# Evacuation and hi/lo split of the transposed merged activations, with SBUF and PSUM placement for the output projection

A Trainium2 kernel in raw Bass, reviewed for correctness before it was run.

## The reference

~~~python
import math
import jax, jax.numpy as jnp
from jax import lax
import numpy as np
D_MODEL = 1024
BATCH = 1
SEQ = 256
DEPTH = 2
CHUNK = 64
HEAD_DIM = 64
SSM_WIDTH = D_MODEL // 4
ATT_WIDTH = (D_MODEL - SSM_WIDTH) // 2
RET_WIDTH = D_MODEL - SSM_WIDTH - ATT_WIDTH
ATT_HEADS = ATT_WIDTH // HEAD_DIM
RET_HEADS = RET_WIDTH // HEAD_DIM
IN_COLS = 3 * ATT_WIDTH + 4 * RET_WIDTH + SSM_WIDTH
ATT_LEFT_CHUNKS = 8
ATT_BAND = (ATT_LEFT_CHUNKS + 1) * CHUNK
REL_CLIP = 256
ROPE_BASE = 10000.0
SSM_GROUP = 16
SSM_GROUPS = SSM_WIDTH // SSM_GROUP
SSM_STATE = 64
PEER_HEADS = 8
PEER_TOPK = 16
PEER_NKEYS = 128
PEER_QDIM = 256
PEER_N = PEER_NKEYS * PEER_NKEYS
PEER_BLOCK = 128
EPS = 1e-6
kernel_name = 'hybrid_streaming_encoder_block'
def _rms(x):
    xf = x.astype(jnp.float32)
    return xf * lax.rsqrt(jnp.mean(xf * xf, axis=-1, keepdims=True) + EPS)
def rms_norm(x, gain):
    return (_rms(x) * gain.astype(jnp.float32)).astype(x.dtype)
def chunk_attention(q, k, v, rel_bias):
    b, l, h, dh = q.shape
    nc = l // CHUNK
    qc = q.reshape(b, nc, CHUNK, h, dh)
    kc = k.reshape(b, nc, CHUNK, h, dh)
    vc = v.reshape(b, nc, CHUNK, h, dh)
    pad = ((0, 0), (ATT_LEFT_CHUNKS, 0), (0, 0), (0, 0), (0, 0))
    kp = jnp.pad(kc, pad)
    vp = jnp.pad(vc, pad)
    kb = jnp.concatenate([kp[:, j:j + nc] for j in range(ATT_LEFT_CHUNKS + 1)], axis=2)
    vb = jnp.concatenate([vp[:, j:j + nc] for j in range(ATT_LEFT_CHUNKS + 1)], axis=2)
    scores = jnp.einsum('bnqhd,bnkhd->bnhqk', qc, kb).astype(jnp.float32) * (dh ** -0.5)
    qpos = jnp.arange(CHUNK) + ATT_LEFT_CHUNKS * CHUNK
    kpos = jnp.arange(ATT_BAND)
    rel = jnp.clip(qpos[:, None] - kpos[None, :], -REL_CLIP, REL_CLIP) + REL_CLIP
    bias = rel_bias.astype(jnp.float32)[:, rel]
    key_chunk = jnp.arange(nc)[:, None] + (kpos // CHUNK)[None, :] - ATT_LEFT_CHUNKS
    valid = (key_chunk >= 0)[None, :, None, None, :]
    scores = jnp.where(valid, scores + bias[None, None], -1e30)
    p = jax.nn.softmax(scores, axis=-1).astype(v.dtype)
    out = jnp.einsum('bnhqk,bnkhd->bnqhd', p, vb)
    return out.reshape(b, l, h * dh)
def rotary(x, pos):
    d = x.shape[-1]
    half = d // 2
    inv = ROPE_BASE ** (-jnp.arange(half, dtype=jnp.float32) / half)
    ang = pos.astype(jnp.float32)[:, None] * inv[None, :]
    cos = jnp.cos(ang)[None, :, None, :]
    sin = jnp.sin(ang)[None, :, None, :]
    xf = x.astype(jnp.float32)
    x1, x2 = xf[..., :half], xf[..., half:]
    return jnp.concatenate([x1 * cos - x2 * sin, x1 * sin + x2 * cos], axis=-1)
def retention(q, k, v, g):
    b, l, h, d = q.shape
    nc = l // CHUNK
    pos = jnp.arange(l)
    qf = rotary(q, pos)
    kf = rotary(k, pos) * (d ** -0.5)
    vf = v.astype(jnp.float32)
    log_g = jnp.log1p(-jnp.power(2.0, -5.0 - jnp.arange(h, dtype=jnp.float32)))
    idx = jnp.arange(CHUNK, dtype=jnp.float32)
    intra_decay = jnp.exp(log_g[:, None, None] * jnp.abs(idx[:, None] - idx[None, :]))
    k_decay = jnp.exp(log_g[:, None] * (CHUNK - 1 - idx)[None, :])
    q_decay = jnp.exp(log_g[:, None] * (idx + 1.0)[None, :])
    chunk_decay = jnp.exp(log_g * CHUNK)[None, :, None, None]
    qc = qf.reshape(b, nc, CHUNK, h, d)
    kc = kf.reshape(b, nc, CHUNK, h, d)
    vc = vf.reshape(b, nc, CHUNK, h, d)
    s = jnp.einsum('bnqhd,bnkhd->bnhqk', qc, kc) * intra_decay
    y_intra = jnp.einsum('bnhqk,bnkhe->bnqhe', s, vc)
    upd = jnp.einsum('bnkhd,bnkhe,hk->nbhde', kc, vc, k_decay)
    def step(state, u):
        return chunk_decay * state + u, state
    _, s_prev = lax.scan(step, jnp.zeros((b, h, d, d), jnp.float32), upd)
    y_cross = jnp.einsum('bnqhd,nbhde,hq->bnqhe', qc, s_prev, q_decay)
    y = y_intra + y_cross
    mu = jnp.mean(y, axis=-1, keepdims=True)
    var = jnp.mean(jnp.square(y - mu), axis=-1, keepdims=True)
    y = (y - mu) * lax.rsqrt(var + EPS)
    y = y.reshape(b, l, h * d) * jax.nn.silu(g.astype(jnp.float32))
    return y.astype(v.dtype)
def s5_ssm(u, lam_re, lam_im, log_dt, b_re, b_im, c_re, c_im, d_skip, w_glu):
    bsz, l, w = u.shape
    uf = u.astype(jnp.float32).reshape(bsz, l, SSM_GROUPS, SSM_GROUP)
    dt = jnp.exp(log_dt.astype(jnp.float32))[:, None]
    lr = lam_re.astype(jnp.float32)
    li = lam_im.astype(jnp.float32)
    mag = jnp.exp(lr * dt)
    ab_re = mag * jnp.cos(li * dt)
    ab_im = mag * jnp.sin(li * dt)
    den = lr * lr + li * li
    nr, ni = ab_re - 1.0, ab_im
    f_re = (nr * lr + ni * li) / den
    f_im = (ni * lr - nr * li) / den
    br, bi = b_re.astype(jnp.float32), b_im.astype(jnp.float32)
    bb_re = f_re[..., None] * br - f_im[..., None] * bi
    bb_im = f_re[..., None] * bi + f_im[..., None] * br
    bu_re = jnp.einsum('gpc,blgc->blgp', bb_re, uf)
    bu_im = jnp.einsum('gpc,blgc->blgp', bb_im, uf)
    a_re = jnp.broadcast_to(ab_re, bu_re.shape)
    a_im = jnp.broadcast_to(ab_im, bu_im.shape)
    def combine(e1, e2):
        ar1, ai1, br1, bi1 = e1
        ar2, ai2, br2, bi2 = e2
        return (ar2 * ar1 - ai2 * ai1,
                ar2 * ai1 + ai2 * ar1,
                ar2 * br1 - ai2 * bi1 + br2,
                ar2 * bi1 + ai2 * br1 + bi2)
    _, _, x_re, x_im = lax.associative_scan(combine, (a_re, a_im, bu_re, bu_im), axis=1)
    y = (jnp.einsum('gcp,blgp->blgc', c_re.astype(jnp.float32), x_re)
         - jnp.einsum('gcp,blgp->blgc', c_im.astype(jnp.float32), x_im)
         + d_skip.astype(jnp.float32).reshape(SSM_GROUPS, SSM_GROUP) * uf)
    y = jax.nn.gelu(y.reshape(bsz, l, w))
    z = y @ w_glu.astype(jnp.float32)
    out = z[..., :w] * jax.nn.sigmoid(z[..., w:])
    return out.astype(u.dtype)
def peer(h, w_q, subkeys, u_tab, v_tab):
    b, l, dm = h.shape
    t = b * l
    hf = h.reshape(t, dm)
    q = (hf @ w_q).astype(jnp.float32).reshape(t, PEER_HEADS, 2, PEER_QDIM // 2)
    s = jnp.einsum('thsd,hskd->thsk', q, subkeys.astype(jnp.float32))
    top_s, top_i = lax.top_k(s, PEER_TOPK)
    cand_s = top_s[:, :, 0, :, None] + top_s[:, :, 1, None, :]
    cand_i = top_i[:, :, 0, :, None] * PEER_NKEYS + top_i[:, :, 1, None, :]
    best_s, best_pos = lax.top_k(cand_s.reshape(t, PEER_HEADS, PEER_TOPK * PEER_TOPK), PEER_TOPK)
    expert = jnp.take_along_axis(cand_i.reshape(t, PEER_HEADS, PEER_TOPK * PEER_TOPK), best_pos, axis=-1)
    gate = jax.nn.softmax(best_s, axis=-1)
    nblk = t // PEER_BLOCK
    def block(args):
        hb, eb, gb = args
        ub = jnp.take(u_tab, eb, axis=0)
        vb = jnp.take(v_tab, eb, axis=0)
        act = jax.nn.gelu(jnp.einsum('thkd,td->thk', ub, hb).astype(jnp.float32))
        return jnp.einsum('thk,thkd->td', (gb * act).astype(vb.dtype), vb)
    out = lax.map(block, (hf.reshape(nblk, PEER_BLOCK, dm),
                          expert.reshape(nblk, PEER_BLOCK, PEER_HEADS, PEER_TOPK),
                          gate.reshape(nblk, PEER_BLOCK, PEER_HEADS, PEER_TOPK)))
    return out.reshape(b, l, dm).astype(h.dtype)
def setup_inputs(seed: int = 0) -> dict:
    key = jax.random.key(seed)
    ks = jax.random.split(key, 26)
    f32 = jnp.float32
    nrm = lambda k, shape, scale: jax.random.normal(k, shape, f32) * scale
    lam_re = -0.5 + nrm(ks[7], (DEPTH, SSM_GROUPS, SSM_STATE), 0.01)
    lam_im = (jnp.pi * jnp.arange(SSM_STATE, dtype=f32))[None, None, :] + nrm(ks[8], (DEPTH, SSM_GROUPS, SSM_STATE), 0.01)
    log_dt = jax.random.uniform(ks[9], (DEPTH, SSM_GROUPS), f32, math.log(1e-3), math.log(1e-1))
    return {
        'x': nrm(ks[0], (BATCH, SEQ, D_MODEL), 1.0),
        'c': nrm(ks[1], (BATCH, D_MODEL), 1.0),
        'w_ada': nrm(ks[2], (DEPTH, D_MODEL, 6 * D_MODEL), 0.5 * D_MODEL ** -0.5),
        'b_ada': nrm(ks[3], (DEPTH, 6 * D_MODEL), 0.02),
        'norm_mix': 1.0 + nrm(ks[4], (DEPTH, D_MODEL), 0.05),
        'norm_ffn': 1.0 + nrm(ks[5], (DEPTH, D_MODEL), 0.05),
        'w_in': nrm(ks[6], (DEPTH, D_MODEL, IN_COLS), D_MODEL ** -0.5),
        'rel_bias': nrm(ks[10], (DEPTH, ATT_HEADS, 2 * REL_CLIP + 1), 0.2),
        'ssm_lambda_re': lam_re,
        'ssm_lambda_im': lam_im,
        'ssm_log_dt': log_dt,
        'ssm_b_re': nrm(ks[11], (DEPTH, SSM_GROUPS, SSM_STATE, SSM_GROUP), (2 * SSM_GROUP) ** -0.5),
        'ssm_b_im': nrm(ks[12], (DEPTH, SSM_GROUPS, SSM_STATE, SSM_GROUP), (2 * SSM_GROUP) ** -0.5),
        'ssm_c_re': nrm(ks[13], (DEPTH, SSM_GROUPS, SSM_GROUP, SSM_STATE), (2 * SSM_STATE) ** -0.5),
        'ssm_c_im': nrm(ks[14], (DEPTH, SSM_GROUPS, SSM_GROUP, SSM_STATE), (2 * SSM_STATE) ** -0.5),
        'ssm_d': nrm(ks[15], (DEPTH, SSM_WIDTH), 1.0),
        'w_glu': nrm(ks[16], (DEPTH, SSM_WIDTH, 2 * SSM_WIDTH), SSM_WIDTH ** -0.5),
        'merge_gain': 1.0 + nrm(ks[17], (DEPTH, D_MODEL), 0.05),
        'w_out': nrm(ks[18], (DEPTH, D_MODEL, D_MODEL), D_MODEL ** -0.5),
        'peer_w_q': nrm(ks[19], (DEPTH, D_MODEL, PEER_HEADS * PEER_QDIM), D_MODEL ** -0.5),
        'peer_subkeys': nrm(ks[20], (DEPTH, PEER_HEADS, 2, PEER_NKEYS, PEER_QDIM // 2), (PEER_QDIM // 2) ** -0.5),
        'peer_u': nrm(ks[21], (DEPTH, PEER_N, D_MODEL), D_MODEL ** -0.5),
        'peer_v': nrm(ks[22], (DEPTH, PEER_N, D_MODEL), 0.5),
        'final_norm': 1.0 + nrm(ks[23], (D_MODEL,), 0.05),
    }
def reference(x, c, w_ada, b_ada, norm_mix, norm_ffn, w_in, rel_bias, ssm_lambda_re, ssm_lambda_im,
              ssm_log_dt, ssm_b_re, ssm_b_im, ssm_c_re, ssm_c_im, ssm_d, w_glu, merge_gain, w_out,
              peer_w_q, peer_subkeys, peer_u, peer_v, final_norm):
    b, l, dm = x.shape
    sizes = [ATT_WIDTH] * 3 + [RET_WIDTH] * 4 + [SSM_WIDTH]
    splits = [int(v) for v in np.cumsum(sizes)[:-1]]
    cond = jax.nn.silu(c)
    for layer in range(DEPTH):
        mod = (cond @ w_ada[layer] + b_ada[layer])[:, None, :]
        sh1, sc1, g1, sh2, sc2, g2 = jnp.split(mod, 6, axis=-1)
        hmix = rms_norm(x, norm_mix[layer]) * (1.0 + sc1) + sh1
        proj = hmix @ w_in[layer]
        qa, ka, va, qr, kr, vr, gr, us = jnp.split(proj, splits, axis=-1)
        hs = lambda t: t.reshape(b, l, -1, HEAD_DIM)
        att = chunk_attention(hs(qa), hs(ka), hs(va), rel_bias[layer])
        ret = retention(hs(qr), hs(kr), hs(vr), gr)
        ssm = s5_ssm(us, ssm_lambda_re[layer], ssm_lambda_im[layer], ssm_log_dt[layer],
                     ssm_b_re[layer], ssm_b_im[layer], ssm_c_re[layer], ssm_c_im[layer],
                     ssm_d[layer], w_glu[layer])
        merged = jnp.concatenate([_rms(att), ret.astype(jnp.float32), _rms(ssm)], axis=-1)
        merged = (merged * merge_gain[layer].astype(jnp.float32)).astype(x.dtype)
        x = x + g1 * (merged @ w_out[layer])
        hffn = rms_norm(x, norm_ffn[layer]) * (1.0 + sc2) + sh2
        x = x + g2 * peer(hffn, peer_w_q[layer], peer_subkeys[layer], peer_u[layer], peer_v[layer])
    return rms_norm(x, final_norm)
_drawn_inputs = setup_inputs
def setup_inputs(seed=0):
    import zlib
    import numpy as np
    out = dict(_drawn_inputs(seed))
    spreads = {}
    factors = {'ssm_lambda_re': 64.0,
     'ssm_lambda_im': 23.27,
     'ssm_log_dt': 24.531,
     'ssm_b_re': 30.712,
     'ssm_b_im': 32.528,
     'ssm_c_re': 30.944,
     'ssm_c_im': 33.032}
    for name, (base, spread) in spreads.items():
        noise = np.random.default_rng([zlib.crc32(name.encode()), seed]).standard_normal(out[name].shape)
        drawn = base * np.exp(spread * noise) if base else spread * noise
        out[name] = __import__('jax').numpy.asarray(drawn.astype(out[name].dtype))
    for name, factor in factors.items():
        out[name] = (out[name] * factor).astype(out[name].dtype)
    return out
~~~

## The kernel before

This version failed with a data race:

~~~text
PsumBankConflict: PSUM bank conflict (core 0): DVE READ(ps) and the earlier Activation READ(ps) both use PSUM bank 0, partitions 0-31, and nothing orders them: the earlier instruction is Activation instruction #81 and engine DVE is only synchronized with Activation instructions through #80. Two engines may not access one 2048-byte PSUM bank within the same 32-partition quadrant at the same time, reads included and whether or not their bytes overlap (here partitions 0-127 on Activation and 0-127 on DVE): the bank is one single-ported RAM per partition and the hardware does not arbitrate. On trn2 the NEFF runs to completion and NRT reports TRAINIUM_NC_ERROR_TYPE_PSUM_COLLISION (NRT_EXEC_COMPLETED_WITH_ERR, code 1004), a colliding read can return corrupted data and a colliding Activation or DVE write is mostly dropped; measured for every pairing of a PE write, an Activation read or write and a DVE read or write in one block, clean across quadrants and across banks. Order the two with a semaphore wait, or put them on different banks. (neuron-cc's scheduler fences such pairs, in a pass concourse does not run; Tile serializes the accesses to each PSUM bank.)
Prior Instruction I-7022 : ACT Activation out=[dt.float32r@merged_T_hi_159_set+256:[[2048, 128], [1, 256]]] in=[dt.float32@ps_set+256:[[4096, 128], [1, 256]], 0, dt.float32@cols_177_set+65:[[196, 128], [1, 1]], 0] func=ActivationFunctionType.Copy  update:S[merged_T_hi_done]++1
[cut]
~~~

Parts that the change does not touch are left out, as marked.

~~~python
import math
from contextlib import ExitStack
import numpy as np
import concourse.bass as bass
from concourse import mybir
F32 = mybir.dt.float32
F32R = mybir.dt.float32r
U32 = mybir.dt.uint32
BF16 = mybir.dt.bfloat16
ALU = mybir.AluOpType
ACT = mybir.ActivationFunctionType
AX = mybir.AxisListType
P = 128
L = 2
D = 1024
T = 256
KT = D // P
TT = T // P
CHUNK = 64
HD = 64
NH = 6
AW = NH * HD
SW = 256
STATES = 64
GCH = 16
ST = 16 * STATES // P
IN_COLS = 3 * AW + 4 * AW + SW
IN_TILES = IN_COLS // P
PH = 8
NK = 128
TOPK = 16
NE = NK
EPS = 1e-6
NEG = -1e30
MT_FIRST, MT_LAST = (0, 1, 2, 6, 7), (3, 4, 5)
MT_AT = dict(zip(MT_FIRST + MT_LAST, (0, 256, 512, 768, 1024, 1536, 1792, 2048)))
LAG = 2
PAIRS = [(0, 2, 16, 0), (2, 4, 8, 32), (4, 8, 4, 48), (8, 16, 1, 64)]
NCAND = 72
TWO_PI_HI = 6.28125
TWO_PI_LO = 2.0 * math.pi - 6.28125
ROUND = 1.5 * 2.0 ** 23
PI = 3.1415925
A_TOP = 11
A_RING = 11
A_GATE = 9
AHEAD = A_TOP + A_GATE
TAIL_RING = 9
NM = NE - AHEAD
AHEAD_TILE = 82
FETCH_TILE = 40
AHEAD_AT = (5, 8, 11, 14)
COND_TILE = 24
ADA_TILE = 26
N_ADA = 40
N_LATER = 96 - N_ADA
C_BADA, C_NMIX, C_NFFN, C_GAIN, C_D, C_LRE, C_LIM, C_LDT = 0, 48, 56, 64, 72, 74, 82, 90
C_ALL = 98
SH1, SC1, G1, SH2, SC2, G2 = range(6)
def trunk(nc, xT, c, cols, fcol, w_ada, w_in, w_out, w_q, w_glu, rel_bias, b_re, b_im, c_re, c_im,
          subkeys, u_tab, v_tab, ident_c, iota_c, decay_c, rope_c, perm_c, mask_c, outT):
    ctx = ExitStack()
    with ctx:
# ... lines 64 to 66 left out
        def sem(name):
            return ctx.enter_context(nc.semaphore(name))
        WT = at("gates_T", 0, [P, NE, T])
        HT = at("h_T", 0, [P, KT, T])
        MERGED = at("merged", 16384, [P, TT, D])
        QA = at("q_att_T", 10240, [P, 2, 3, T])
        KA = at("k_att_T", 2816, [P, 3, T])
        VA = at("v_att", 3584, [P, TT, AW])
        QK = at("qk_ret_T", 4352, [P, 6, T])
        VR = at("v_ret", 5888, [P, TT, AW])
        GR = at("g_ret", 6656, [P, TT, AW])
        UT = at("u_ssm_T", 7424, [P, 2, T])
        SQ = at("squares", 7936, [P, KT, T])
        SAB = at("scores_ab", 7936, [P, NH * (P + T)])
        SA = SAB[:, 0:NH * P].rearrange("p (h t) -> p h t", h=NH)
        SB = SAB[:, NH * P:].rearrange("p (h t) -> p h t", h=NH)
        PT = at("probs_T", 10240, [P, 18, P])
# ... lines 84 to 87 left out
        BIAS = at("rel_bias_rows", 17152, [P, NH, T])
        ROPE = at("rope", 18688, [P, 2, T])
        YSQ = at("y_squares", 19968, [P, 2 * NH, HD])[:, :, :]
        YR = at("y_ret", 19200, [P, TT, AW])
        ROT = at("rotated", 19968, [P, 6, T])
        QM = at("q_ret_masked", 21760, [P, 2, 3, T])
        MT = at("merged_T", 21504, [P, KT, T])
        DIAG = at("rstd_diagonal", 50688, [P, TT, P])
        RS = at("rstd", 53064, [P, TT])
        ADAN = at("next_w_ada_ring", 0, [P, 4, D])
        ADA = at("w_ada_ring", 24576, [P, 8, D])
        QT = at("query_T", 2048, [P, 2, T])
        SUBT = at("subkeys_T", 4096, [P, 16, NK])
        KS = at("key_scores", 6144, [P, TT, 16, NK])
        CAND = at("candidates", 10240, [P, 2, 2, NCAND])
        PICKW = at("picked_keys", 10752, [P, 2, TOPK, TT, P], BF16)
        COUNT = at("rows_passed", 18944, [P, TT * P])
# ... lines 105 to 107 left out
        BEST = at("best", 15872, [P, TT, PH, TOPK])
        POS = at("best_pos", 16128, [P, TT, PH, TOPK], U32)
        PF = at("best_pos_f", 16384, [P, TT, PH, TOPK])
        PM = at("past_64", 16640, [P, TT, PH, TOPK])
        AF = at("pos_a_f", 16896, [P, TT, PH, TOPK])
        BF = at("pos_b_f", 17152, [P, TT, PH, TOPK])
        GATE = at("gates", 17408, [P, TT, P])
        GSUM = at("gate_sum", 18176, [P, TT, PH])
        ACC = at("mixed", 2048, [P, TT, D])
        X = at("x_T", 32768, [P, KT, T])
        UH = at("u_hi", 38912, [P, 2, KT, P], F32R)
        UL = at("u_lo", 40960, [P, 2, KT, P], F32R)
        VH = at("v_hi", 43008, [P, 2, D], F32R)
        VL = at("v_lo", 45056, [P, 2, D], F32R)
        HB = at("h_hi_lo", 47104, [P, 2, KT, T], F32R)
        HH = HB[:, 0, :, :]
        HL = HB[:, 1, :, :]
        TRIG = [[(at("cos_0", 38912, [P, 4, T]), at("sin_0", 39936, [P, 4, T])),
# ... lines 126 to 128 left out
        ZRE = at("z_re", 40960, [P, 4, T])
        ZIM = at("z_im", 41984, [P, 4, T])
        TA = at("tmp_a", 43008, [P, 4, T])
        TB = at("tmp_b", 44032, [P, 4, T])
        CFRE = at("cf_re", 45056, [P, ST, 32])
        CFIM = at("cf_im", 46080, [P, ST, 32])
        BTRE = at("b_re_T", 47104, [P, 2, P])
        BTIM = at("b_im_T", 47360, [P, 2, P])
        WGLU = at("w_glu_sb", 47616, [P, 2, 2 * SW])
        YG = at("y_gelu_T", 48640, [P, 2, T])
        BRAW = at("b_raw", 49152, [P, 2, 2, STATES])
        CRAW = at("c_raw", 49408, [P, 2, ST, GCH])
        CTMP = at("c_tmp", 49664, [P, 4, ST, GCH])
        ZG = at("z_gate", 50176, [P, TT, SW])
        CB = at("cond", 23552, [P, D])
        RING = at("weight_ring", 34816, [P, 4, D])
        CBN = at("next_cond", 4096, [P, D])
        RAWU = [at(f"u_ahead_{a}", 2560 if a == 10 else 19200 + 1024 * a, [P, KT, P]) for a in range(A_TOP)]
        GEA = at("gelu_ahead", 29440, [P, A_TOP, T])
        H32 = at("h_fp32", 45056, [P, KT, T])
        RAWG = (at("u_ahead_even", 43008, [P, KT, P]), RING[:, 3, :].rearrange("p (k n) -> p k n", n=P))
        GEG = at("gelu_ahead_late", 44032, [P, 4, T])
        GER = at("gelu_back", 5120, [P, AHEAD, T])
        GHA = at("gated_ahead_hi", 10240, [P, AHEAD, T], F32R)
        GLA = at("gated_ahead_lo", 15360, [P, AHEAD, T], F32R)
        V_AT = (0, 1024, 2048, 3072, 4096, 20480, 21504, 22528, 23552)
        RAWV = [at(f"v_tail_{a}", o, [P, D]) for a, o in enumerate(V_AT)]
        KEPT = nc.dram_tensor("gelu_kept", (L, P, AHEAD, T), F32, kind="Internal").ap()
        SCR = at("scratch_row", 42496, [P, AW])
        RINGL = at("weight_ring_lo", 34816, [P, 4, D], F32R)
        MHH = at("mix_h_hi", 7936, [P, KT, T], F32R)
        MHL = at("mix_h_lo", 14848, [P, KT, T], F32R)
        WIH = at("w_in_hi", 11776, [P, 3, KT, P], F32R)
        WOH = at("w_out_hi", 43008, [P, 4, KT, P], F32R)
        MTH = at("merged_T_hi", 21504, [P, KT, T], F32R)
        MTL = at("merged_T_lo", 0, [P, KT, T], F32R)
        ANGLE = [at("angles", 44032, [P, 4, T]), at("next_angles", 28672, [P, 4, T])]
        TURNS = [at("turns", 10240, [P, 4, T]), at("next_turns", 29696, [P, 4, T])]
        WQH = at("w_q_hi", 38912, [P, 2, KT, P], F32R)
        WQL = at("w_q_lo", 40960, [P, 2, KT, P], F32R)
        OHA = at("onehot_gate", 38912, [P, 4, 4, P])
        OHB = at("onehot_key", 40960, [P, 4, 4, P])
        GE = at("gelu", 51200, [P, 2, T])
        G32 = at("gated", 51712, [P, T])
        GH = at("gated_hi", 51968, [P, T], F32R)
        GL = at("gated_lo", 52224, [P, T], F32R)
        ONES = at("ones", 51200, [P, P])
        IOTA = at("iota", 51328, [P, T])
        IDENT = at("ident", 51584, [P, P])
        SELT = at("picks_T", 51712, [P, 3, T])
        COLS = at("cols", 52480, [P, L, C_ALL])
        FCOL = at("final_gain", 52680, [P, KT])
        MODS = [at("mod", 52688, [P, 6, KT]), at("next_mod", 53072, [P, 6, KT])]
        AMP = at("amp", 52736, [P, KT])
        MASK = at("masks", 52944, [P, 10])
        SM = at("softmax_stat", 52752, [P, 4, 12])
        SV = at("ssm_vec", 52800, [P, 15, ST])
        ADA8 = at("ada_dots", 52928, [P, KT])
        POOL_GROUPS = (0, 3, 6)
        ACT_GROUPS = (1, 3, 5, 7)
        KB = len(POOL_GROUPS)
        KEY4 = at("key_columns", 52960, [P, 4, 8])
        ZERO4 = at("zeros", 52992, [P, 4])
        IDENTB = at("ident_bf16", 53000, [P, P], BF16)
        RMS = at("rms_stat", 52936, [P, 4])
        PS = ctx.enter_context(nc.psum_tensor("ps", [P, 8, 512], F32))
        ps = PS[:, :, :].rearrange("p b n -> p (b n)")
        in_x = sem("x_loaded")
        in_cols = sem("cols_loaded")
# ... lines 198 to 244 left out
        ao_mm = sem("att_product")
        wide_mm = sem("wide_product_tile_used")
        ssm_e = sem("ssm_exp_in")
        ssm_x = sem("ssm_exp_out")
        ssm_a = sem("ssm_angle_in")
        ssm_s = sem("ssm_sine_out")
        bt_done = sem("b_masked")
        bu_mm = sem("bu_product")
        bu_ev = sem("bu_taken")
        xs_done = sem("states_done")
        cf_done = sem("cf_done")
        sy_mm = sem("ssm_y_product")
        sy_in = sem("ssm_y_sum")
        sy_gelu = sem("ssm_gelu_done")
        glu_mm = sem("glu_product")
        glu_gate = sem("glu_gate_done")
        merged = sem("merged_done")
        mt_mm = sem("merged_transposed")
        mt_hi = sem("merged_T_hi_done")
        mt_split = sem("merged_T_split")
        wo_mm = sem("w_out_product")
        q_mm = sem("query_product")
        q_ev = sem("query_taken")
        ks_mm = sem("key_scores_product")
        ks_ev = sem("key_scores_taken")
        gate_in = sem("gate_shifted")
        gate_exp = sem("gate_exp")
        gates_ready = sem("gates_ready")
        pickt_mm = sem("picks_transposed")
        pickt = sem("picks_T_taken")
        onehot = sem("gate_onehots_done")
        in_ssm = sem("in_ssm_tables")
        ident_ready = sem("ident_bf16_ready")
        wq_hi = sem("w_q_hi_done")
        wq_split = sem("w_q_split")
        f_done = sem("ssm_factors_done")
        act_step = sem("scalar_step")
# ... lines 282 to 320 left out
        NSTREAM = IN_TILES + KT + 16
# ... lines 322 to 325 left out
        def expert_pos(l, v, b):
            full, slot = (NSTREAM + 1) // 4 + NM // 2, 2 * v + b
            n = (NSTREAM + 1) // 4 - (1 if slot == 3 else 0)
            return slot, l * full - (l if slot == 3 else 0) + n + 1
        LATE_STORES = [len(range(i, A_GATE, 4)) for i in range(4)]
        def ahead_loaded(l, a):
            pair = a % A_RING // 2
            tiles = [b // A_RING for b in range(A_TOP) if b % A_RING // 2 == pair]
            return in_ahead[pair], 16 * (l * len(tiles) + sum(b <= a // A_RING for b in tiles))
        TILE_IN, TILE_OUT, TILE_Q = 0, IN_TILES, IN_TILES + KT
        IN_ORDER = [21, 22, 9, 10, 11, 12, 13, 14, 0, 1, 2, 3, 4, 5, 6, 7, 8, 15, 16, 17, 18, 19, 20]
        ADA_BEHIND = [16 + min(8, 2 * max(0, n - 3)) for n in range(15)] + [26, 28, 30, 32, 32, 32, 32, 32, 32, 40]
        N_PROJ = 20
        SPLIT_FROM = (4, 2)
        N_SPLIT = [14 - j + KT for j in SPLIT_FROM]
        def split_at(l, j):
            return sum(N_SPLIT[:l]) + (j - SPLIT_FROM[l] if j < 14 else j - TILE_OUT + 14 - SPLIT_FROM[l]) + 1
        MT_ORDER = MT_FIRST + MT_LAST
        W_OUT_AT = [5, 0, 1, 2, 3, 4, 6, 7]
        block = ctx.enter_context(nc.Block())
        @block.sync
        def _(sp):
            for l in range(L):
                def ada(m):
                    if m >= 8:
                        sp.wait_ge(ada_used, m - 7)
                    sp.dma_start(ADA[:, m % 8, :], w_ada[0, m * P:(m + 1) * P, :]).then_inc(in_ada[m % 8], 16)
                def stream(n):
                    slot, value = ring_pos(l, n)
                    if n >= 4:
                        m = n - 4
                        if m < TILE_OUT:
                            g, a = divmod(m - 14, 3)
                            if m < 14:
                                sp.wait_ge(proj_mm, l * N_PROJ + m + 1)
                            elif a < 2:
                                sp.wait_ge(wide_mm, l * 6 + 2 * g + a + 1)
# ... lines 363 to 375 left out
                if l == 0:
                    sp.dma_start(COLS[:, :, :], cols).then_inc(in_cols, 16)
                    sp.dma_start(IOTA[:, :], iota_c).then_inc(in_iota, 16)
                    sp.dma_start(CB[:, :], bass.AP(c.tensor, 0, [[0, P], [1, D]])).then_inc(in_c, 16)
# ... lines 380 to 398 left out
                sp.dma_start(BIAS[:, :, :], bass.AP(rel_bias.tensor, l * NH * 513 + 129,
                                                    [[1, P], [513, NH], [1, T]])).then_inc(in_mix, 16)
                sp.dma_start(MT[:, 0, 0:P], perm_c).then_inc(in_perm, 16)
                m = 16
                for n in range(4, NSTREAM):
# ... lines 404 to 498 left out
        def _(pe):
# ... lines 500 to 514 left out
            for l in range(L):
# ... lines 516 to 663 left out
                for d in range(KT):
                    pe.wait_ge(w_split, split_at(l, TILE_OUT + d))
                    o = W_OUT_AT[d] * T
                    three_passes(ps[:, o:o + T], WOH[:, d % 4, :, :], TILE_OUT + d, MTH, MTL, MT_ORDER,
                                 mt_split if d == 0 else None).then_inc(wo_mm, 1)
                    if d == KT - 2:
                        sum_squares(2 * l + 1, range(4))
# ... lines 671 to 810 left out
        def _(pool):
# ... lines 812 to 819 left out
            for l in range(L):
                def weight_low(j):
# ... lines 822 to 824 left out
                    gp.tensor_tensor(RINGL[:, slot, :].rearrange("p (k n) -> p k n", n=P),
                                     RING[:, slot, :].rearrange("p (k n) -> p k n", n=P), hi.bitcast(F32),
                                     ALU.subtract).then_inc(w_split, 1)
                pool.wait_ge(in_small, 32)
                pool.wait_ge(in_ssm, 80 * (l + 1))
# ... lines 830 to 857 left out
                for n in range(16):
                    slot, _ = ring_pos(l, TILE_Q + n)
                    pool.wait_ge(wq_hi, l * 16 + n + 1)
                    gp.tensor_tensor(WQL[:, n % 2, :, :], RING[:, slot, :].rearrange("p (k n) -> p k n", n=P),
                                     WQH[:, n % 2, :, :].bitcast(F32), ALU.subtract).then_inc(wq_split, 1)
                def copy_keys(b, tok):
                    nc.gpsimd.tensor_tensor(KEY4[:, b, 0:4], SELT[:, 1, bass.ds(tok, 4)], ZERO4[:, :], ALU.add).then_inc(key_copied, 1)
# ... lines 865 to 901 left out
        def _(act):
            fn = nc.scalar.activation
            def w_q_high(l, n):
                slot, value = ring_pos(l, TILE_Q + n)
                act.wait_ge(in_ring[slot], value)
                fn(WQH[:, n % 2, :, :], RING[:, slot, :].rearrange("p (k n) -> p k n", n=P), ACT.Copy).then_inc(wq_hi, 1)
            def norm(n):
                for k in range(KT):
# ... lines 910 to 922 left out
            for l in range(L):
                def ssm_exp(l, n):
# ... lines 925 to 927 left out
                    else:
                        fn(SV[:, 0, :], COLS[:, l, C_LDT:C_LDT + ST], ACT.Exp).then_inc(ssm_x, 1)
                def ssm_sine(l):
                    act.wait_ge(ssm_a, 3 * l + 1)
                    fn(SV[:, 6, :], SV[:, 5, :], ACT.Sin)
                    fn(SV[:, 7, :], SV[:, 5, :], ACT.Sin, scale=0.5).then_inc(ssm_s, 1)
                def trig(l, u, step):
                    cos, sin = TRIG[l][u]
                    if step == 0:
                        act.wait_ge(ssm_a, 3 * l + 2 + u)
                        fn(cos[:, :, :], sin[:, :, :], ACT.Sin, scale=0.5).then_inc(act_step, 1)
                    elif step == 1:
                        act.wait_ge(act_step, 4 * l + 2 * u + 1)
# ... lines 941 to 943 left out
                    else:
                        act.wait_ge(act_step, 4 * l + 2 * u + 2)
                        fn(cos[:, :, :], cos[:, :, :], ACT.Copy, scale=-2.0, bias=1.0).then_inc(ssm_s, 1)
                if l == 0:
                    act.wait_ge(in_cols, 16)
# ... lines 949 to 956 left out
                else:
                    slot, value = ring_pos(l, 2)
                    act.wait_ge(in_ring[slot], value)
                    fn(WIH[:, 2, :, :], RING[:, slot, :].rearrange("p (k n) -> p k n", n=P), ACT.Copy).then_inc(w_hi, 1)
                norm(2 * l)
                shift(2 * l, SH1)
# ... lines 963 to 965 left out
                def taken(j):
                    o, scale = place[j]
                    act.wait_ge(proj_mm, l * N_PROJ + j + 1)
                    if scale is None:
                        for parity in range(2):
                            last = fn(o[:, parity, :], PS[:, 5 + j % 3, 0:T], ACT.Copy, scale=MASK[:, 6 + parity:7 + parity])
                        last.then_inc(proj_ev, 1)
                    else:
                        fn(o, PS[:, 5 + j % 3, 0:o.shape[-1]], ACT.Copy).then_inc(proj_ev, 1)
                def mix_high(k):
                    fn(MHH[:, k, :], HT[:, k, :], ACT.Copy).then_inc(mh_hi, 1)
                def weight_high(j):
                    slot, value = ring_pos(l, j)
# ... lines 979 to 983 left out
                    else:
                        hi = WOH[:, (j - TILE_OUT) % 4, :, :]
                        if j - TILE_OUT >= 4:
                            act.wait_ge(wo_mm, l * KT + j - TILE_OUT - 3)
                    fn(hi, RING[:, slot, :].rearrange("p (k n) -> p k n", n=P), ACT.Copy).then_inc(w_hi, 1)
                act.wait_ge(h_done, (l + 1) * KT)
                for k in range(KT):
# ... lines 991 to 1011 left out
                act.wait_ge(att_sub, l + 1)
                fn(SAB[:, :], SAB[:, :], ACT.Exp).then_inc(att_exp, 1)
                taken(16)
                taken(17)
                act.wait_ge(pt_mm, l + 1)
                fn(PT[:, :, :], ps[:, 0:18 * P].rearrange("p (n k) -> p n k", k=P), ACT.Copy).then_inc(pt_ev, 1)
                act.wait_ge(mvar, 2 * l + 1)
                fn(SM[:, 3, :], SM[:, 3, :], ACT.Sqrt).then_inc(mstd, 1)
                act.wait_ge(mvar, 2 * l + 2)
                fn(RMS[:, :], RMS[:, :], ACT.Sqrt).then_inc(mstd, 1)
                for j in range(18, N_PROJ):
                    act.wait_ge(proj_mm, l * N_PROJ + j + 1)
                    fn(GR[:, j - 18, :], PS[:, 5 + j % 3, 0:AW], ACT.Silu).then_inc(proj_ev, 1)
                for d in range(2):
                    weight_high(TILE_OUT + d)
                for part, ks in enumerate((MT_FIRST, MT_LAST)):
                    act.wait_ge(mt_mm, 2 * l + part + 1)
                    for k in ks:
                        fn(MTH[:, k, :], ps[:, MT_AT[k]:MT_AT[k] + T], ACT.Copy,
                           scale=COLS[:, l, C_GAIN + k:C_GAIN + k + 1]).then_inc(mt_hi, 1)
                for d in range(2, KT):
                    weight_high(TILE_OUT + d)
                w_q_high(l, 0)
                norm(2 * l + 1)
                for k in range(KT):
                    act.wait_ge(normed, (2 * l + 1) * KT + k + 1)
                    fn(HH[:, k, :], HT[:, k, :], ACT.Identity, bias=MODS[l][:, SH2, k:k + 1]).then_inc(h_hi, 1)
                for k in range(KT):
                    last = fn(H32[:, k, :], HT[:, k, :], ACT.Identity, bias=MODS[l][:, SH2, k:k + 1])
                last.then_inc(h32_done, 1)
                def gelu_ahead(a):
                    act.wait_ge(ahead_mm, l * AHEAD + a + 1)
                    fn(GEA[:, a, :], PS[:, 2 + a % 2, 0:T], ACT.Gelu_apprx_tanh).then_inc(ahead_gelu, 1)
                for n in range(16):
                    act.wait_ge(q_mm, l * 16 + n + 1)
                    if n >= 2:
                        act.wait_ge(ks_mm, l * 16 + n - 1)
                    fn(QT[:, n % 2, :], PS[:, 4 + n % 2, 0:T], ACT.Copy).then_inc(q_ev, 1)
                    if n + 2 < 16:
                        w_q_high(l, n + 2)
# ... lines 1052 to 1060 left out
                fn(SELT[:, :, :].rearrange("p a (t k) -> p a t k", t=TT), PS[:, 0:TT, 0:3 * P].rearrange("p t (a k) -> p a t k", a=3),
                   ACT.Copy).then_inc(pickt, 1)
                def apply_gates(c, i, tok):
                    act.wait_ge(onehot, l * 64 + i * 8 + c + 1)
                    for q in range(4):
                        last = fn(OHA[:, c % 4, q, :], OHA[:, c % 4, q, :], ACT.Copy, scale=SELT[:, 2, tok + q:tok + q + 1])
                    last.then_inc(onehot_gated, 1)
                def gates(c, i, tok):
                    act.wait_ge(w_mm, l * 64 + i * 8 + c + 1)
                    fn(WT[:, :, tok:tok + 4], PS[:, c % 4, :].rearrange("p (t i) -> p i t", t=4), ACT.Copy).then_inc(w_ev, 1)
                def gelu_late(i):
                    act.wait_ge(ahead_mm, l * AHEAD + A_TOP + i + 1)
# ... lines 1073 to 1088 left out
                def u_high(e, b, i):
                    slot, n = expert_pos(l, 0, b)
                    act.wait_ge(in_ring[slot], i * 16 + n * 16)
                    return fn(UH[:, b, :, :], RING[:, slot, :].rearrange("p (k n) -> p k n", n=P), ACT.Copy).then_inc(u_hi, 1)
                def v_high(e, b, i):
                    slot, n = expert_pos(l, 1, b)
                    act.wait_ge(in_ring[slot], i * 16 + n * 16)
                    return fn(VH[:, b, :], RING[:, slot, :], ACT.Copy).then_inc(v_hi, 1)
                def gelu(e, b):
                    act.wait_ge(s_mm, e + 1)
                    fn(GE[:, b, :], PS[:, 4 + b, T:2 * T], ACT.Copy).then_inc(s_low, 1)
                    act.wait_ge(s_sum, e + 1)
                    return fn(GE[:, b, :], GE[:, b, :], ACT.Gelu_apprx_tanh).then_inc(gelu_done, 1)
# ... lines 1102 to 1132 left out
                for t in range(AHEAD):
                    act.wait_ge(in_tail[t % TAIL_RING], 16 * (len(range(t % TAIL_RING, AHEAD, TAIL_RING)) * l + t // TAIL_RING + 1))
                    act.wait_ge(v_used, l * NE + NM + t - 1)
                    fn(VH[:, t % 2, :], RAWV[t % TAIL_RING][:, :], ACT.Copy).then_inc(v_hi, 1)
                    if l < L - 1:
                        if t in (0, 1):
# ... lines 1139 to 1145 left out
                act.wait_ge(acc_half, l + 1)
                fn(ACC[:, 0, :], ps[:, 0:D], ACT.Copy).then_inc(acc_ev, 1)
                act.wait_ge(v_used, l * NE + NE)
                fn(ACC[:, 1, 512:D], ps[:, D + 512:2 * D], ACT.Copy).then_inc(acc_ev1, 1)
            norm(2 * L)
        @block.vector
        def _(dve):
# ... lines 1153 to 1217 left out
            for l in range(L):
                def ssm_angle(l):
                    dve.wait_ge(ssm_x, 2 * l + 1)
                    v.tensor_tensor(SV[:, 1, :], COLS[:, l, C_LRE:C_LRE + ST], SV[:, 0, :], ALU.mult).then_inc(ssm_e, 1)
                    link(v.tensor_tensor(SV[:, 3, :], COLS[:, l, C_LIM:C_LIM + ST], SV[:, 0, :], ALU.mult))
                    for step in range(5):
# ... lines 1224 to 1260 left out
                def ada(i):
# ... lines 1262 to 1265 left out
                    dve.wait_ge(ada_used, (i + 1) * 8)
                    v.tensor_tensor(MODS[0][:, i, :], ADA8[:, :], COLS[:, 0, i * 8:i * 8 + 8], ALU.add).then_inc(mod_done, 1)
                    dve.wait_ge(mod_done, i + 1)
                if l == 0:
# ... lines 1270 to 1282 left out
                for k in range(KT):
                    dve.wait_ge(mh_hi, l * KT + k + 1)
                    v.tensor_tensor(MHL[:, k, :], HT[:, k, :], MHH[:, k, :].bitcast(F32), ALU.subtract).then_inc(mh_split, 1)
                if l == 0:
                    v.tensor_copy(IDENTB[:, :], IDENT[:, :]).then_inc(ident_ready, 1)
# ... lines 1288 to 1291 left out
                for u in range(2):
                    COS, SIN = TRIG[l][u]
# ... lines 1294 to 1303 left out
                    link(v.tensor_tensor(TB[:, :, :], SIN[:, :, :], bre, ALU.mult))
                    v.tensor_tensor(ZIM[:, :, :], TA[:, :, :], TB[:, :, :], ALU.subtract).then_inc(bu_ev, 1)
                    dve.wait_ge(bu_ev, 2 * l + u + 1)
                    for r in range(4):
# ... lines 1308 to 1314 left out
                    link(v.tensor_tensor(SIN[:, :, :], SIN[:, :, :], ZRE[:, :, :], ALU.mult))
                    v.tensor_tensor(ZRE[:, :, :], TA[:, :, :], TB[:, :, :], ALU.subtract)
                    v.tensor_tensor(ZIM[:, :, :], COS[:, :, :], SIN[:, :, :], ALU.add).then_inc(xs_done, 1)
                    dve.wait_ge(xs_done, 2 * l + u + 1)
                dve.wait_ge(in_mix, 32 * (l + 1))
                dve.wait_ge(rot_mm, l + 1)
                v.tensor_tensor(ROT[:, :, :], ps[:, 0:1536].rearrange("p (a t) -> p a t", t=T),
                                ROPE[:, 1, :].unsqueeze(1).to_broadcast([P, 6, T]), ALU.mult).then_inc(rot_read, 1)
                link(v.tensor_tensor(QK[:, :, :], QK[:, :, :], ROPE[:, 0, :].unsqueeze(1).to_broadcast([P, 6, T]), ALU.mult))
                dve.wait_ge(sy_mm, 2 * l + 2)
                for u in range(2):
                    last = v.scalar_tensor_tensor(YG[:, u, :], UT[:, u, :], COLS[:, l, C_D + u:C_D + u + 1],
                                                  PS[:, 4, u * T:(u + 1) * T], ALU.mult, ALU.add)
                last.then_inc(sy_in, 1)
# ... lines 1329 to 1336 left out
                for t in range(TT):
                    link(v.tensor_tensor_reduce(out=SCR[:, 0:SW], in0=ZG[:, t, :], in1=ZG[:, t, :],
                                                scale=1.0, scalar=0.0, op0=ALU.mult, op1=ALU.add,
                                                accum_out=RMS[:, 2 + t:3 + t]))
                if l == 0:
                    ada(2)
                dve.wait_ge(att_mm, l + 1)
                v.tensor_tensor(SA[:, :, :], ps[:, 0:768].rearrange("p (h t) -> p h t", h=NH),
                                bass.AP(BIAS, P - 1, [[NH * T, P], [T, NH], [-1, P]]), ALU.add)
                link(v.tensor_tensor(SB[:, :, :], ps[:, 768:2304].rearrange("p (h t) -> p h t", h=NH),
                                     bass.AP(BIAS, T - 1, [[NH * T, P], [T, NH], [-1, T]]), ALU.add))
                v.memset(SA[0:CHUNK, :, CHUNK:P], NEG)
                link(v.memset(SB[0:CHUNK, :, T - CHUNK:T], NEG))
                v.reduce_max(SM[:, 0, 0:NH], SA[:, :, :], AX.X).then_inc(att_in, 1)
                link(v.reduce_max(SM[:, 0, NH:12], SB[:, :, :], AX.X))
                v.tensor_tensor(SA[:, :, :], SA[:, :, :], SM[:, 0, 0:NH].unsqueeze(2).to_broadcast([P, NH, P]), ALU.subtract)
                v.tensor_tensor(SB[:, :, :], SB[:, :, :], SM[:, 0, NH:12].unsqueeze(2).to_broadcast([P, NH, T]),
                                ALU.subtract).then_inc(att_sub, 1)
                dve.wait_ge(ret_mm, l + 1)
                dve.wait_ge(in_dec, 32 * (l + 1))
                v.tensor_tensor(SR0[:, :, :], ps[:, 0:1536].rearrange("p (h t) -> p h t", h=NH), DEC0[:, :, :], ALU.mult)
                v.tensor_tensor(SR1[:, :, :], ps[:, 1536:2304].rearrange("p (h t) -> p h t", h=NH), DEC1[:, :, :],
                                ALU.mult).then_inc(ret_in, 1)
                dve.wait_ge(att_exp, l + 1)
# ... lines 1361 to 1380 left out
                for t in range(TT):
                    link(v.tensor_tensor_reduce(out=SCR[:, 0:AW], in0=MERGED[:, t, 0:AW], in1=MERGED[:, t, 0:AW],
                                                scale=1.0, scalar=0.0, op0=ALU.mult, op1=ALU.add,
                                                accum_out=RMS[:, t:t + 1]))
                v.tensor_scalar(RMS[:, 2:4], RMS[:, 2:4], 1.0 / SW, EPS, ALU.mult, ALU.add)
                v.tensor_scalar(RMS[:, 0:2], RMS[:, 0:2], 1.0 / AW, EPS, ALU.mult, ALU.add).then_inc(mvar, 1)
                dve.wait_ge(mstd, 2 * l + 1)
                link(v.reciprocal(SM[:, 3, :], SM[:, 3, :]))
                dve.wait_ge(mstd, 2 * l + 2)
                link(v.reciprocal(RMS[:, :], RMS[:, :]))
                for t in range(TT):
                    v.tensor_scalar(MERGED[:, t, 2 * AW:D], ZG[:, t, :], RMS[:, 2 + t:3 + t], None, ALU.mult)
                    last = v.tensor_scalar(MERGED[:, t, 0:AW], MERGED[:, t, 0:AW], RMS[:, t:t + 1], None, ALU.mult)
                last.then_inc(merged, 1)
                link(v.tensor_tensor(yr, yr, SM[:, 3, :].unsqueeze(2).to_broadcast([P, 12, HD]), ALU.mult))
                dve.wait_ge(proj_ev, (l + 1) * N_PROJ)
                v.tensor_tensor(MERGED[:, :, AW:2 * AW], YR[:, :, :], GR[:, :, :], ALU.mult).then_inc(merged, 1)
                for i, k in enumerate(MT_ORDER):
                    dve.wait_ge(mt_hi, l * KT + i + 1)
                    v.scalar_tensor_tensor(MTL[:, k, :], ps[:, MT_AT[k]:MT_AT[k] + T], COLS[:, l, C_GAIN + k:C_GAIN + k + 1],
                                           MTH[:, k, :].bitcast(F32), ALU.mult, ALU.subtract).then_inc(mt_split, 1)
                if l == 0:
                    ada(4)
                link(v.scalar_tensor_tensor(AMP[:, :], MODS[l][:, SC2, :], 1.0, COLS[:, l, C_NFFN:C_NFFN + KT],
                                            ALU.add, ALU.mult))
                for d in range(KT):
                    dve.wait_ge(wo_mm, l * KT + d // 2 * 2 + 2)
                    v.scalar_tensor_tensor(X[:, d, :], ps[:, W_OUT_AT[d] * T:(W_OUT_AT[d] + 1) * T], MODS[l][:, G1, d:d + 1], X[:, d, :],
                                           ALU.mult, ALU.add).then_inc(x_ready, 1)
                dve.wait_ge(x_ready, (2 * l + 1) * KT)
                rms(2 * l + 1)
                def h_low(k):
                    dve.wait_ge(h_hi, l * KT + k + 1)
                    v.scalar_tensor_tensor(HL[:, k, :], HT[:, k, :], MODS[l][:, SH2, k:k + 1], HH[:, k, :].bitcast(F32), ALU.add,
                                           ALU.subtract).then_inc(h_split, 1)
                norm(2 * l + 1, AMP, h_low)
                def pairs(m):
                    h, t = m // 2, m % 2
                    cand = CAND[:, t, :, :]
# ... lines 1420 to 1442 left out
                for t in range(TT):
                    last = v.tensor_tensor(gate[:, t], BEST[:, t, :, :], BEST[:, t, :, 0:1].to_broadcast([P, PH, TOPK]), ALU.subtract)
                last.then_inc(gate_in, 1)
                flat = lambda a: a[:, :, :, :].rearrange("p t h k -> p (t h k)")
                pos, past, row, col, count = flat(PF), flat(PM), flat(AF), flat(BF), COUNT[:, :]
                v.tensor_copy(I16F[:, :, :, :], I16[:, :, :, :])
                link(v.tensor_copy(PF[:, :, :, :], POS[:, :, :, :]))
                link(v.tensor_scalar(past, pos, 64.0, 0.0, ALU.subtract, ALU.max))
                v.tensor_copy(row, past)
                link(v.tensor_tensor(col, pos, past, ALU.subtract))
                for width, starts in ((16, (16, 32)), (8, (40, 48)), (4, (52, 56, 60, 64))):
                    link(v.tensor_scalar(count, pos, float(starts[0]), None, ALU.is_ge))
# ... lines 1455 to 1496 left out
                def u_low(e, b):
                    dve.wait_ge(u_hi, e + 1)
                    v.tensor_tensor(UL[:, b, :, :], RING[:, b, :].rearrange("p (k n) -> p k n", n=P),
                                    UH[:, b, :, :].bitcast(F32), ALU.subtract).then_inc(u_split, 1)
                def v_low(e, b):
                    dve.wait_ge(v_hi, e + (l * AHEAD + 1))
                    v.tensor_tensor(VL[:, b, :], RING[:, 2 + b, :], VH[:, b, :].bitcast(F32), ALU.subtract).then_inc(v_split, 1)
                def gated(e, b, i, first=False):
                    dve.wait_ge(s_low, e + 1)
# ... lines 1506 to 1514 left out
                    dve.wait_ge(g_hi, e + 1)
                    v.tensor_tensor(GL[:, :], G32[:, :], GH[:, :].bitcast(F32), ALU.subtract).then_inc(g_ready, 1)
                dve.wait_ge(w_ev, (l + 1) * 64)
                u_low(E0, 0)
# ... lines 1519 to 1528 left out
                def gate_ahead(t):
# ... lines 1530 to 1532 left out
                    dve.wait_ge(ahead_hi, t + (l * AHEAD + 1))
                    v.tensor_tensor(GLA[:, t, :], GER[:, t, :], GHA[:, t, :].bitcast(F32), ALU.subtract).then_inc(ahead_split, 1)
                def later_ada(m, n, mod, bias):
                    for j in range(8):
# ... lines 1537 to 1569 left out
                for t in range(AHEAD):
                    dve.wait_ge(v_hi, l * NE + NM + t + 1)
                    v.tensor_tensor(VL[:, t % 2, :], RAWV[t % TAIL_RING][:, :], VH[:, t % 2, :].bitcast(F32), ALU.subtract).then_inc(v_split, 1)
                    if l < L - 1:
                        if t == 1:
# ... lines 1575 to 1581 left out
                dve.wait_ge(v_used, l * NE + NE)
                v.tensor_copy(ACC[:, 1, 0:512], ps[:, D:D + 512]).then_inc(acc_ev1, 1)
                v.memset(ONES[:, :], 1.0).then_inc(ones_ready, 1)
                for k in range(KT):
# ... lines 1586 to 1627 left out
_ORDER = ["xT", "c", "cols", "fcol", "w_ada", "w_in", "w_out", "w_q", "w_glu", "rel_bias", "b_re", "b_im", "c_re",
          "c_im", "subkeys", "u_tab", "v_tab", "ident_c", "iota_c", "decay_c", "rope_c", "perm_c", "mask_c"]
def kernel(**inputs):
# ... lines 1631 to 1636 left out
    for name in _ORDER:
        a = np.ascontiguousarray(data[name])
        arrays[f"in_{name}_dram"] = a
        args.append(nc.dram_tensor(f"in_{name}_dram", a.shape, mybir.dt.from_np(a.dtype), kind="ExternalInput").ap())
    out = nc.dram_tensor("out_T_dram", (D, T), F32, kind="ExternalOutput")
# ... lines 1642 to 1645 left out
~~~

## The change

The scalar engine becomes the only reader of the transposed merged activations in PSUM. It applies the merge gain and stores them in fp32 in `MT`, and the vector engine forms the float32r high and low parts from that SBUF copy. The high part gets its own place at 7936, because `MT` now occupies 21504. The output projection tiles are laid out as whole-bank pairs starting in bank 7, so the vector engine updates the residual from a bank the tensor engine has finished.

~~~diff
--- before.py
+++ after.py
@@ -159,9 +159,9 @@
         MHH = at("mix_h_hi", 7936, [P, KT, T], F32R)
         MHL = at("mix_h_lo", 14848, [P, KT, T], F32R)
         WIH = at("w_in_hi", 11776, [P, 3, KT, P], F32R)
         WOH = at("w_out_hi", 43008, [P, 4, KT, P], F32R)
-        MTH = at("merged_T_hi", 21504, [P, KT, T], F32R)
+        MTH = at("merged_T_hi", 7936, [P, KT, T], F32R)
         MTL = at("merged_T_lo", 0, [P, KT, T], F32R)
         ANGLE = [at("angles", 44032, [P, 4, T]), at("next_angles", 28672, [P, 4, T])]
         TURNS = [at("turns", 10240, [P, 4, T]), at("next_turns", 29696, [P, 4, T])]
         WQH = at("w_q_hi", 38912, [P, 2, KT, P], F32R)
@@ -259,8 +259,9 @@
         glu_mm = sem("glu_product")
         glu_gate = sem("glu_gate_done")
         merged = sem("merged_done")
         mt_mm = sem("merged_transposed")
+        mt_ev = sem("merged_T_taken")
         mt_hi = sem("merged_T_hi_done")
         mt_split = sem("merged_T_split")
         wo_mm = sem("w_out_product")
         q_mm = sem("query_product")
@@ -340,9 +341,9 @@
         N_SPLIT = [14 - j + KT for j in SPLIT_FROM]
         def split_at(l, j):
             return sum(N_SPLIT[:l]) + (j - SPLIT_FROM[l] if j < 14 else j - TILE_OUT + 14 - SPLIT_FROM[l]) + 1
         MT_ORDER = MT_FIRST + MT_LAST
-        W_OUT_AT = [5, 0, 1, 2, 3, 4, 6, 7]
+        W_OUT_AT = [14, 15, 0, 1, 2, 3, 4, 5]
         block = ctx.enter_context(nc.Block())
         @block.sync
         def _(sp):
             for l in range(L):
@@ -1026,10 +1027,10 @@
                     weight_high(TILE_OUT + d)
                 for part, ks in enumerate((MT_FIRST, MT_LAST)):
                     act.wait_ge(mt_mm, 2 * l + part + 1)
                     for k in ks:
-                        fn(MTH[:, k, :], ps[:, MT_AT[k]:MT_AT[k] + T], ACT.Copy,
-                           scale=COLS[:, l, C_GAIN + k:C_GAIN + k + 1]).then_inc(mt_hi, 1)
+                        fn(MT[:, k, :], ps[:, MT_AT[k]:MT_AT[k] + T], ACT.Copy,
+                           scale=COLS[:, l, C_GAIN + k:C_GAIN + k + 1]).then_inc(mt_ev, 1)
                 for d in range(2, KT):
                     weight_high(TILE_OUT + d)
                 w_q_high(l, 0)
                 norm(2 * l + 1)
@@ -1395,11 +1396,12 @@
                 link(v.tensor_tensor(yr, yr, SM[:, 3, :].unsqueeze(2).to_broadcast([P, 12, HD]), ALU.mult))
                 dve.wait_ge(proj_ev, (l + 1) * N_PROJ)
                 v.tensor_tensor(MERGED[:, :, AW:2 * AW], YR[:, :, :], GR[:, :, :], ALU.mult).then_inc(merged, 1)
                 for i, k in enumerate(MT_ORDER):
+                    dve.wait_ge(mt_ev, l * KT + i + 1)
+                    v.tensor_copy(MTH[:, k, :], MT[:, k, :]).then_inc(mt_hi, 1)
                     dve.wait_ge(mt_hi, l * KT + i + 1)
-                    v.scalar_tensor_tensor(MTL[:, k, :], ps[:, MT_AT[k]:MT_AT[k] + T], COLS[:, l, C_GAIN + k:C_GAIN + k + 1],
-                                           MTH[:, k, :].bitcast(F32), ALU.mult, ALU.subtract).then_inc(mt_split, 1)
+                    v.tensor_tensor(MTL[:, k, :], MT[:, k, :], MTH[:, k, :].bitcast(F32), ALU.subtract).then_inc(mt_split, 1)
                 if l == 0:
                     ada(4)
                 link(v.scalar_tensor_tensor(AMP[:, :], MODS[l][:, SC2, :], 1.0, COLS[:, l, C_NFFN:C_NFFN + KT],
                                             ALU.add, ALU.mult))
~~~

## The check

The check is the build for the chip, then a run in the instruction-level simulator with its race detector on. The run must end, and the outputs must be finite and agree with the reference within bounds. The ways it can end:

A. it passes
B. a data race: two accesses to the same memory (SBUF, PSUM or DRAM) that nothing orders, a PSUM bank conflict among them
C. a semaphore race: a wait that different increments can meet, or an increment or clear that is not ordered with a wait and can change what the wait sees
D. deadlock or hang: instructions wait on each other for ever, whether the build finds the cycle, the simulator stops, or the run times out
E. NaN or inf turns up in an output or on the way
F. wrong values: finite, but they differ from the reference by more than the check allows
G. a read of memory that was never written or still holds another tile's data, or an access out of bounds
H. the build refuses the kernel: no space, an operand or instruction that the hardware rules do not allow, or a check of the builder such as low-precision accumulation
I. the chip stops the program with an error

## The review, before the run

**The reported conflict.** ACT now runs `fn(MT[:, k, :], ps[...])` and increments `mt_ev`. DVE works from `MT` alone, so the ACT/DVE read pair on bank 0 is gone. `MT_FIRST` occupies banks 0–2 and `MT_LAST` banks 3–4, so PE can transpose the last part while ACT reads the first.

**Semaphore counts.** ACT increments `mt_ev` 5 + 3 = 8 times per layer, in `MT_FIRST` then `MT_LAST` order. DVE waits for `l * KT + i + 1` in `MT_ORDER`, which is the same order. `mt_hi` is now incremented and awaited by DVE, which orders `tensor_copy` before the subtraction that reads `MTH`. `mt_split` still rises by 8 per layer. No cycle is visible.

**PSUM of the projection.** `W_OUT_AT = [14, 15, 0, 1, 2, 3, 4, 5]` puts d=0,1 in bank 7, d=2,3 in bank 0, d=4,5 in bank 1 and d=6,7 in bank 2. The DVE wait `d // 2 * 2 + 2` matches these pairs, so PE has left a bank before DVE reads it. This satisfies the bank-by-quadrant rule on the Trainium skill's PSUM page. Product d=0 waits on `mt_split`. ACT's earlier reads of bank 7 (`taken(17)`) precede `mt_ev`, so they are ordered. The bank used by `sum_squares` is not visible. If it is bank 7, DVE's read of d=1 would also need checking.

**MT at 21504.** It covers 21504–23552, over `QM` and the permutation. Retention feeds the merged data, and ACT waits for `mt_mm`, so both are dead. The `RAWU` slots that overlap it load later. `MT` dies at `mt_split`, earlier than the old `MTH` did at that address.

**MTL at 0.** It lies over `HT`. DVE waits for the last `proj_ev` before writing, and `HT` is rewritten only after all of `x_ready`. Safe.

**MTH at 7936, before the write.** It covers 7936–9984. `MHH` serves only the split projection tiles, which are finished by then. `SAB` is read by the transposes behind `pt_mm`; ACT waits for that and later raises `mt_ev`. Safe.

**MTH at 7936, while it is live.** This place deserves the least trust. `SQ = at("squares", 7936, [P, KT, T])` has exactly the same 2048 words. `MTH` must survive until product d=7, since every `three_passes` call reads all eight k of it.

PE runs `sum_squares(2 * l + 1, range(4))` at `d == KT - 2`, before d=7 is issued. The squares of X[0..3] must therefore be written before the last product starts. If ACT waited for all eight products before squaring, PE would wait for ever at that line.

The squares can be released early. DVE updates X[0] once `wo_mm` reaches 2 and increments `x_ready`. ACT's `norm(2 * l + 1)` can then square tile 0 while PE still reads `MTH[:, 0, :]` for d=2 to 7. No visible wait puts that write after those reads. The low-level result would also be wrong, since d=7 would multiply squares in place of merged values.

In the old version `MTH` sat at 21504 and did not touch `SQ`. The body of `norm` is cut. The move is safe only if the odd norms write their squares somewhere other than `SQ`. No other squares buffer of that size is visible; `YSQ` has 768 words.

**Dtypes and numerics.** `MTH` is written as F32R by `tensor_copy`, and the low part is the remainder against its bits. DVE already writes F32R outputs elsewhere. Gain times transpose is now rounded to fp32 once and then split, which should be accurate enough. Operands start on partition 0, and the tile shapes agree.

Chances: A 0.29, B 0.60, C 0.01, D 0.02, E 0.01, F 0.04, G 0.01, H 0.02, I 0.00.

Forecast: B.

## The result

The version failed with a data race.

~~~text
RaceCondition: Single-core race (core 0)
WRITE(squares_59) without proper synchronization with prior op READ(merged_T_hi_159) which is PE instruction #717, but this WRITE is only synchronized with PE instructions through #690.
Prior Instruction I-2120 :  PE Matmult out=[dt.float32@ps_set+1024:[[4096, 128], [1, 256]]] in=[dt.float32r@merged_T_hi_159_set:[[2048, 128], [1, 256]], dt.float32r@weight_ring_lo_154_set+1024:[[4096, 128], [1, 128]]] start_tensor_calc=False stop_tensor_calc=False tile_size=(128, 128) tile_position=(0, 0) 
Current Instruction I-7049 : ACT Activation wait:S[x_ready]>=1 out=[dt.float32@squares_59_set:[[2048, 128], [1, 256]]] in=[dt.float32@x_T_95_set:[[2048, 128], [1, 256]], 0, 1, 0] func=ActivationFunctionType.Square  update:S[squared]++1
~~~

## The repair

A later version passed the same check. Against the failing version:

~~~diff
--- before.py
+++ after.py
@@ -154,19 +154,19 @@
         V_AT = (0, 1024, 2048, 3072, 4096, 20480, 21504, 22528, 23552)
         RAWV = [at(f"v_tail_{a}", o, [P, D]) for a, o in enumerate(V_AT)]
         KEPT = nc.dram_tensor("gelu_kept", (L, P, AHEAD, T), F32, kind="Internal").ap()
         SCR = at("scratch_row", 42496, [P, AW])
         RINGL = at("weight_ring_lo", 34816, [P, 4, D], F32R)
         MHH = at("mix_h_hi", 7936, [P, KT, T], F32R)
         MHL = at("mix_h_lo", 14848, [P, KT, T], F32R)
         WIH = at("w_in_hi", 11776, [P, 3, KT, P], F32R)
         WOH = at("w_out_hi", 43008, [P, 4, KT, P], F32R)
-        MTH = at("merged_T_hi", 7936, [P, KT, T], F32R)
+        MTH = at("merged_T_hi", 12544, [P, KT, T], F32R)
         MTL = at("merged_T_lo", 0, [P, KT, T], F32R)
         ANGLE = [at("angles", 44032, [P, 4, T]), at("next_angles", 28672, [P, 4, T])]
         TURNS = [at("turns", 10240, [P, 4, T]), at("next_turns", 29696, [P, 4, T])]
         WQH = at("w_q_hi", 38912, [P, 2, KT, P], F32R)
         WQL = at("w_q_lo", 40960, [P, 2, KT, P], F32R)
         OHA = at("onehot_gate", 38912, [P, 4, 4, P])
         OHB = at("onehot_key", 40960, [P, 4, 4, P])
         GE = at("gelu", 51200, [P, 2, T])
         G32 = at("gated", 51712, [P, T])
~~~

## Why

The fault is the new address of `MTH`. `MTH = at("merged_T_hi", 7936, [P, KT, T], F32R)` lies exactly on `SQ = at("squares", 7936, [P, KT, T])`: both are 8 × 256 = 2048 words, 7936 to 9984. Tile k of one is tile k of the other.

`MTH` must live until the last output product, because each `three_passes(...)` call reads all of `MT_ORDER`. The squares of the next norm start before that:

1. DVE updates `X[:, 0, :]` after `dve.wait_ge(wo_mm, l * KT + d // 2 * 2 + 2)`, so after two products, and increments `x_ready`.
2. ACT finishes its `weight_high` calls and `w_q_high(l, 0)`, then enters `norm(2 * l + 1)`. Its Square waits on `S[x_ready]>=1` and writes `squares_59_set` at offset 0, which is `SQ[:, 0, :]`.
3. PE still reads `MTH[:, 0, :]` for later products.

The quoted Matmult writes `ps_set+1024`. 1024 / 256 = 4, and 4 stands at d=6 in `W_OUT_AT = [14, 15, 0, 1, 2, 3, 4, 5]`. Its input is `merged_T_hi` at offset 0, so k=0, against low weights. The threshold of 1 places this in layer 0, since `dve.wait_ge(x_ready, (2 * l + 1) * KT)` shows the count ending at 8 after the eight updates of this loop in layer 0, and at 24 in layer 1.

ACT does know part of PE's progress. `act.wait_ge(wo_mm, l * KT + j - TILE_OUT - 3)` at d=7 asks for 4, so d=0 to 3 are ordered. `RINGL` shares its address with `RING`, so refilling the ring for `w_q_high(l, 0)` probably also waits for d=4; that line is cut. If a product is 8 × 3 = 24 matmuls and nothing else is counted, #690 ends d=4, #691–714 are d=5, and #717 is the third of d=6. This fits but is not shown.

More than a race is very likely wrong. PE runs `sum_squares(2 * l + 1, range(4))` after d=6 and before d=7. If it waits for those squares, as its use requires, d=7 then multiplies squares for k=0 to 3. A run without the race detector is not shown.

The repair is one line: `MTH = at("merged_T_hi", 12544, [P, KT, T], F32R)`, covering 12544 to 14592. It no longer meets `SQ`. It begins where `PT` ends (10240 + 18 × 128 = 12544) and lies inside `WIH` (11776 to 14848), whose split projection tiles are done. This cures the fault: both the unordered write and the overwriting before d=7 disappear, with no wait added. The passing run decides that nothing else live is hit, including any buffer in the cut lines.

The `mt_ev` chain, the fp32 `MT` copy and the new `W_OUT_AT` stay as they were and are not the cause. The earlier PSUM conflict is not the error reported here.

## On a chip

It would do harm on a chip: ACT can overwrite merged values that PE has still to read, and d=7 would read squares if, as its use requires, `sum_squares` waits for them first. This rests on the shared address and the code order, and on the Trainium skill's page "Trainium Architecture — The Big Picture", which says that engines run independently and that unsynchronised access to the same memory is a real hazard. No chip run is shown.

## The review in hindsight

The review was right, and the deciding step was to compare the new range with every other buffer at 7936 and then ask about lifetime: "`SQ = at("squares", 7936, [P, KT, T])` has exactly the same 2048 words." It then used `sum_squares` at `d == KT - 2` to show that squares must be written before the last product, which made the overlap in time follow if the squares go to `SQ` and `sum_squares` waits for them; both bodies are cut. It also saw that d=7 would get wrong data.

One step is too broad: "ACT's `norm(2 * l + 1)` can then square tile 0 while PE still reads `MTH[:, 0, :]` for d=2 to 7. No visible wait puts that write after those reads." The visible `act.wait_ge(wo_mm, l * KT + j - TILE_OUT - 3)`, taken at d=7, asks for a count of 4 before the norm, so d=2 and d=3 are ordered. By the review's own argument d=7 comes after the squares of X[0..3], so its reads of those tiles are overwritten rather than raced. The reported race is at d=6, within what remains.

The 0.29 left on passing rested on the cut body of `norm`, which could have written elsewhere; that caution was fair.

## What to carry to other kernels

When a buffer moves to a new address in a hand-placed memory map, list every other name over that range and compare lifetimes to the last read, not only whether the old contents are dead at the first write. A following stage that starts early, such as a norm released tile by tile while the products still run, shortens the time its scratch space is free. A wait that orders the data a stage reads does not by itself order the space it writes: check the write against the slowest reader of whatever lay there.
